# A change to a kernel

A Trainium2 kernel in Tile for eight cores. Each change is traced through the code before it is run; then its result is given, and at the end why.

## The inputs

From the reference program:

~~~python
D_MODEL = 1024
BATCH = 1
SEQ = 512
DEPTH = 1
N_MIXERS = 2
EPS = 1e-6
POOL_WINDOWS = (2, 4, 8, 16)
POOL_GROUPS = 4
POOL_GC = D_MODEL // POOL_GROUPS
MLSTM_HEADS = 8
MLSTM_DV = D_MODEL // MLSTM_HEADS
MLSTM_DQK = MLSTM_DV // 2
QK_W = MLSTM_HEADS * MLSTM_DQK
V_W = MLSTM_HEADS * MLSTM_DV
IN_W = 2 * QK_W + 2 * V_W + 2 * MLSTM_HEADS
CONV_K = 4
CHUNK = 64
N_GROUPS = 4
EXPERTS_PER_GROUP = 4
N_EXPERTS = N_GROUPS * EXPERTS_PER_GROUP
TOP_K = 2
D_FF_EXPERT = D_MODEL // 2
N_POOL = (DEPTH + N_MIXERS - 1) // N_MIXERS
N_MLSTM = DEPTH // N_MIXERS
kernel_name = "hybrid_pool_mlstm_hmoe"
_drawn_inputs = setup_float32
def setup_float32(seed: int = 0) -> dict:
    key = jax.random.key(0)
    ks = jax.random.split(key, 20)
    D = D_MODEL
    f32 = jnp.float32
    nrm = lambda k, shape, s: jax.random.normal(k, shape, f32) * s
    b_f = (jnp.tile(jnp.linspace(3.0, 6.0, MLSTM_HEADS, dtype=f32)[None], (N_MLSTM, 1))
           + nrm(ks[8], (N_MLSTM, MLSTM_HEADS), 0.1))
    return {
        "x": nrm(ks[0], (BATCH, SEQ, D), 1.0),
        "mix_norm": 1.0 + nrm(ks[1], (DEPTH, D), 0.02),
        "pool_w": nrm(ks[2], (N_POOL, POOL_GROUPS, POOL_GC, POOL_GC), POOL_GC ** -0.5),
        "pool_scale": 1.0 + nrm(ks[3], (N_POOL, D), 0.02),
        "w_in": nrm(ks[4], (N_MLSTM, D, IN_W), D ** -0.5),
        "conv_w": nrm(ks[5], (N_MLSTM, CONV_K, 2 * QK_W), CONV_K ** -0.5),
        "conv_b": nrm(ks[6], (N_MLSTM, 2 * QK_W), 0.01),
        "gate_bias_i": nrm(ks[7], (N_MLSTM, MLSTM_HEADS), 0.01),
        "gate_bias_f": b_f,
        "head_norm": 1.0 + nrm(ks[9], (N_MLSTM, V_W), 0.02),
        "w_out": nrm(ks[10], (N_MLSTM, V_W, D), V_W ** -0.5),
        "ffn_norm": 1.0 + nrm(ks[11], (DEPTH, D), 0.02),
        "w_group_router": nrm(ks[12], (DEPTH, D, N_GROUPS), D ** -0.5),
        "b_group_router": nrm(ks[13], (DEPTH, N_GROUPS), 0.01),
        "w_expert_router": nrm(ks[14], (DEPTH, D, N_EXPERTS), D ** -0.5),
        "b_expert_router": nrm(ks[15], (DEPTH, N_EXPERTS), 0.01),
        "w_gate": nrm(ks[16], (DEPTH, N_EXPERTS, D, D_FF_EXPERT), D ** -0.5),
        "w_up": nrm(ks[17], (DEPTH, N_EXPERTS, D, D_FF_EXPERT), D ** -0.5),
        "w_down": nrm(ks[18], (DEPTH, N_EXPERTS, D_FF_EXPERT, D), D_FF_EXPERT ** -0.5),
        "final_norm": 1.0 + nrm(ks[19], (D,), 0.02),
    }
def setup_float32(seed=0):
    import zlib
    import numpy as np
    out = dict(_drawn_inputs(seed))
    spreads = {}
    factors = {'b_group_router': 7.232,
     'b_expert_router': 19.464,
     'final_norm': 8.014,
     'pool_scale': 3.102,
     'ffn_norm': 3.166}
    for name, (base, spread) in spreads.items():
        noise = np.random.default_rng([zlib.crc32(name.encode()), seed]).standard_normal(out[name].shape)
        drawn = base * np.exp(spread * noise) if base else spread * noise
        out[name] = __import__('jax').numpy.asarray(drawn.astype(out[name].dtype))
    for name, factor in factors.items():
        out[name] = (out[name] * factor).astype(out[name].dtype)
    return out
def setup_inputs():
    return {k: jnp.asarray(v).astype(jnp.bfloat16) for k, v in setup_float32(0).items()}
~~~

## The kernel

This version passes the check below.

~~~python
import numpy as np
from concourse import bass, mybir
from concourse.libnrt import PhysicalAddress, logical_to_physical_core_id
from concourse.kernels.custom_comms.operand import get_peer_info
ALL = ("core_a", "core_b", "hbm")
BF = mybir.dt.bfloat16
F32 = mybir.dt.float32
ALU = mybir.AluOpType
ACTF = mybir.ActivationFunctionType
AX = mybir.AxisListType
POOL = mybir.EngineType.Pool
G8 = [list(range(8))]
D = 1024
T = 512
WINDOWS = (2, 4, 8, 16)
E = 96
EPS = 1e-6
def input_shard_spec():
    return {
        "w_gate": (None, ALL, None, None),
        "w_up": (None, ALL, None, None),
        "w_down": (None, ALL, None, None),
    }
def _phys(arm, r):
    lg = arm.logical - arm.logical % 8 + r
    p = logical_to_physical_core_id(lg, arm.node_id_4, trn_type="TRN2")
    return PhysicalAddress.from_phys(p % 128, node_id=arm.node_id_4)
def _peer(arm, r):
    return get_peer_info(arm.pa, _phys(arm, r))
def _incs(arm, senders):
    return sum(
        bin(get_peer_info(_phys(arm, r), arm.pa).peer_dma_mask).count("1") for r in senders
    )
def _pool_matrix():
    b = np.zeros((2, 80, 4, 64), np.float32)
    for first in range(2):
        base = 0 if first == 0 else 64
        for gi, w in enumerate(WINDOWS):
            for t in range(64):
                cnt = min(base + t + 1, w)
                for dt in range(w):
                    src = t - dt
                    if src >= 0:
                        b[first, src, gi, t] += 1.0 / cnt
                    elif first == 1:
                        b[first, 80 + src, gi, t] += 1.0 / cnt
                b[first, t, gi, t] -= 1.0
    sel = np.zeros((2, 80, 64), np.float32)
    sel[0, 0:64] = np.eye(64)
    sel[1, 16:80] = np.eye(64)
    b = b.reshape(2, 80, 256)
    b[1] = np.concatenate([b[1, 64:80], b[1, 0:64]], 0)
    return np.concatenate([b, sel], 2).reshape(2 * 80, 320)
def _consts_bf():
    c = np.zeros((128, 608), np.float32)
    c[:, 0:128] = np.triu(np.ones((128, 128)), 1)
    c[:, 128:256] = 1.0
    c[:, 256:352] = np.arange(1, 97)[None, :]
    c[:, 352:608] = (np.arange(2)[:, None, None] * 16 + np.zeros((1, 8, 1)) + np.arange(1, 17)[None, None, :]).reshape(1, 256)
    return c
def kernel(tc, ins, outs):
    import ml_dtypes
    nc = tc.nc
    out = outs[0][0]
    V, A, P, PE = nc.vector, nc.scalar, nc.gpsimd, nc.tensor
    x = ins["x"][0]
    cbf_d = nc.inline_tensor(_consts_bf().astype(ml_dtypes.bfloat16), name="cbf_d")
    id_d = nc.inline_tensor(np.eye(128).astype(ml_dtypes.bfloat16), name="id_d")
    b_d = nc.inline_tensor(_pool_matrix(), name="b_d")
    pid = nc.sync.partition_id()
    vpid = nc.vector.partition_id()
    with tc.sbuf_pool(name="sb", bufs=1) as sb, tc.psum_pool(name="ps", bufs=1) as ps, tc.manual_schedule():
        def bank(i, shape, dt, name):
            return ps.tile(shape, dt, name=name, tag=f"b{i}")
        mhalf = sb.tile([128, 1], F32, name="mhalf")
        wz = sb.tile([128, 512], BF, name="wz")
        xts = sb.tile([128, 8, 128], BF, name="xts")
        dummy = sb.tile([1, 1], F32, name="dummy")
        V.memset(wz[:], 1.0)
        V.memset(mhalf[:], -0.5)
        V.memset(xts[:, :, 80:128], 0.0)
        dmb = [None]
        def warm(n, b=7):
            if not n:
                return
            if dmb[0] is None or dmb[0][0] != b:
                dmb[0] = (b, bank(b, [128, 512], F32, f"dmb{b}"))
            for _ in range(n):
                PE.matmul(dmb[0][1][:], lhsT=wz[:, 0:128], rhs=wz[:], start=True, stop=True)
        ident_t = sb.tile([128, 128], BF, name="ident")
        A.dma_start(ident_t[:], id_d[:, :])
        ident = ident_t[:]
        pw = [sb.tile([128, 4, 256], BF, name=f"pw{h}") for h in range(2)]
        def ld_pw(q, h):
            q.dma_start(pw[h][:], ins["pool_w"][0][2 * h:2 * h + 2].rearrange("g (k p) d -> p (g k) d", p=128))
        ld_pw(A, 0)
        A.activation(dummy[:], mhalf[0:1, :], ACTF.Exp)
        vecs = sb.tile([24, 128], BF, name="vecs")
        wre = sb.tile([8, 128, 16], BF, name="wre")
        wrg = sb.tile([8, 128, 4], BF, name="wrg")
        rb = sb.tile([64, 20], BF, name="rb")
        P.dma_start(vecs[0:8, :], ins["ffn_norm"][0].rearrange("(k p) -> k p", p=128))
        P.dma_start(vecs[8:16, :], ins["pool_scale"][0].rearrange("(k p) -> k p", p=128))
        P.dma_start(vecs[16:24, :], ins["mix_norm"][0].rearrange("(k p) -> k p", p=128))
        P.dma_start(wre[:], ins["w_expert_router"][0].rearrange("(k p) e -> k p e", p=128))
        P.dma_start(wrg[:], ins["w_group_router"][0].rearrange("(k p) e -> k p e", p=128))
        notfirst = (pid + 7) // 8
        xt = sb.tile([80, D], BF, name="xt")
        nc.sync.dma_start(xt[:], x[bass.ds((pid * 64 + 433 - notfirst * 16) % 433, 80), :])
        b_sb = sb.tile([80, 320], F32, name="b_sb")
        nc.sync.dma_start(b_sb[:], b_d[bass.ds(notfirst * 80, 80), :])
        ld_pw(nc.sync, 1)
        scb = sb.tile([128, D], BF, name="scb")
        nc.sync.dma_start(scb[:], ins["pool_scale"][0:1, :].to_broadcast([128, D]))
        cbf = sb.tile([128, 608], BF, name="cbf")
        nc.sync.dma_start(cbf[:], cbf_d[:, :])
        ffnb = sb.tile([64, D], BF, name="ffnb")
        nc.sync.dma_start(ffnb[:], ins["ffn_norm"][0:1, :].to_broadcast([64, D]))
        ustrict = cbf[:, 0:128]
        ones = cbf[:, 128:256]
        iotae = cbf[:, 256:352]
        iotas = cbf[:, 352:608]
        wg_d, wu_d, wd_d = ins["w_gate"][0], ins["w_up"][0], ins["w_down"][0]
        wg = [[sb.tile([128, 4, 512], BF, name=f"wg{e}{h}") for h in range(2)] for e in range(2)]
        wu = [[sb.tile([128, 4, 512], BF, name=f"wu{e}{h}") for h in range(2)] for e in range(2)]
        wd = [[sb.tile([128, 4, 512], BF, name=f"wd{e}{h}") for h in range(2)] for e in range(2)]
        def ldw(t, src):
            nc.sync.dma_start(t[:], src.rearrange("(k p) f -> p k f", p=128))
        def ldh(t, src, h):
            ldw(t[h], src[h * 512:(h + 1) * 512, :])
        ldh(wg[0], wg_d[0], 0)
        ldh(wg[0], wg_d[0], 1)
        ldh(wu[0], wu_d[0], 0)
        ldh(wu[0], wu_d[0], 1)
        ldh(wg[1], wg_d[1], 0)
        PIECES = ((0, 512), (512, 256), (768, 256))
        xin = [sb.tile([128, 2, 512], BF, name=f"xin{h}") for h in range(2)]
        win = sb.tile([128, 2, 16], BF, name="win")
        yret = [sb.tile([128, 2, n], BF, name=f"yret{o}") for o, n in PIECES]
        fin = [sb.tile([64, 8, 256], BF, name=f"fin{h}") for h in range(4)]
        def rsq(dst, a, b, n, c=EPS):
            P.tensor_scalar(dst, a, b, c, op0=ALU.add, op1=ALU.add)
            P.tensor_tensor(dst, dst, mhalf[0:n, :], op=ALU.pow)
        warm(6)
        junk = sb.tile([128, 512], BF, name="junk")
        junk2 = sb.tile([128, 512], BF, name="junk2")
        ssx = sb.tile([80, 2], F32, name="ssx")
        rx = sb.tile([80, 1], F32, name="rx")
        bp = sb.tile([80, 320], BF, name="bp")
        bpf = sb.tile([80, 256], F32, name="bpf")
        A.activation(junk[0:80, :], xt[:, 0:512], ACTF.Square, scale=1 / 32, accum_out=ssx[:, 0:1])
        V.scalar_tensor_tensor(junk2[0:80, :], xt[:, 512:1024], 1 / 1024, xt[:, 512:1024],
                               op0=ALU.mult, op1=ALU.mult, accum_out=ssx[:, 1:2])
        rsq(rx[:], ssx[:, 0:1], ssx[:, 1:2], 80)
        pwt = [sb.tile([128, 4, 256], BF, name=f"pwt{h}") for h in range(2)]
        pwp = [bank(1 + hh, [128, 4, 256], BF, f"pwp{hh}") for hh in range(2)]
        def tr_pw(hh):
            for gd in range(4):
                g2, dd = gd // 2, gd % 2
                for kk in range(2):
                    PE.transpose(pwp[hh][:, gd, kk * 128:(kk + 1) * 128],
                                 pw[hh][:, g2 * 2 + kk, dd * 128:(dd + 1) * 128], ident)
        tr_pw(0)
        vep = bank(3, [128, 3, 8], BF, "vep")
        PE.transpose(vep[:].rearrange("p a b -> p (a b)"), vecs[:], ident[0:24, 0:24])
        xtp = bank(0, [128, 8, 80], BF, "xtp")
        for k in range(8):
            PE.transpose(xtp[:, k, :], xt[:, k * 128:(k + 1) * 128], ident[0:80, 0:80])
        wrp = bank(6, [128, 20, 8], BF, "wrp")
        for e in range(16):
            PE.transpose(wrp[:, 4 + e, :], wre[:, :, e], ident[0:8, 0:8])
        for e in range(4):
            PE.transpose(wrp[:, e, :], wrg[:, :, e], ident[0:8, 0:8])
        tr_pw(1)
        warm(0)
        A.copy(pwt[0][:], pwp[0][:])
        vc = sb.tile([128, 3, 8], F32, name="vc")
        V.tensor_copy(bp[:, 256:320], b_sb[:, 256:320])
        V.tensor_copy(vc[:], vep[:])
        V.tensor_tensor(vc[:, 1, :], vc[:, 1, :], vc[:, 0, :], op=ALU.mult)
        mixc = vc[:, 2, :]
        w1v = sb.tile([128, 2, 8, 20], F32, name="w1v")
        whl = sb.tile([128, 2, 8, 40], BF, name="whl")
        for a in (1, 0):
            V.tensor_tensor(w1v[:, a], wrp[:].rearrange("p e k -> p k e"),
                            vc[:, a, :].unsqueeze(2).to_broadcast([128, 8, 20]), op=ALU.mult)
        V.tensor_scalar(bp[:, 0:256], b_sb[:, 0:256], rx[:], None, op0=ALU.mult)
        V.tensor_copy(whl[:, :, :, 0:20], w1v[:])
        V.tensor_tensor(whl[:, :, :, 20:40], w1v[:], whl[:, :, :, 0:20], op=ALU.subtract)
        A.copy(xts[:, :, 0:80], xtp[:])
        A.copy(pwt[1][:], pwp[1][:])
        A.activation(bpf[:], b_sb[:, 0:256], ACTF.Copy, scale=rx[:])
        pws = [sb.tile([128, 2, 2, 256], BF, name=f"pws{h}") for h in range(2)]
        scb4 = scb[:].rearrange("p (g d) -> p g d", g=4).unsqueeze(2).to_broadcast([128, 4, 2, 256])
        def mk_pws(eng, h):
            eng.tensor_tensor(pws[h][:], pw[h][:].rearrange("p (g k) d -> p g k d", k=2),
                              scb4[:, 2 * h:2 * h + 2], op=ALU.mult)
        mk_pws(P, 1)
        P.dma_start(rb[:, 0:4], ins["b_group_router"][0:1, :].to_broadcast([64, 4]))
        P.dma_start(rb[:, 4:20], ins["b_expert_router"][0:1, :].to_broadcast([64, 16]))
        ptp = bank(3, [128, 8, 64], F32, "ptp")
        for k in range(8):
            PE.matmul(ptp[:, k, :], lhsT=xt[:, k * 128:(k + 1) * 128],
                      rhs=bp[:, (k // 2) * 64:(k // 2 + 1) * 64], start=True, stop=True)
        pts = sb.tile([128, 8, 64], BF, name="pts")
        V.tensor_tensor(pts[:], ptp[:], mixc.unsqueeze(2).to_broadcast([128, 8, 64]), op=ALU.mult)
        mk_pws(V, 0)
        hps = [bank(4 + h, [64, 512], F32, f"hps{h}") for h in range(2)]
        for h in range(2):
            PE.matmul(hps[h][:], lhsT=bp[:, 256:320], rhs=xt[:, h * 512:(h + 1) * 512], start=True, stop=False)
        mps = bank(6, [128, 8, 20], F32, "mps")
        for g in range(4):
            for kk in range(2):
                n = 0
                for dd in range(2):
                    for w in range(2):
                        PE.matmul(mps[:, g * 2 + kk, :],
                                  lhsT=pwt[g // 2][:, (g % 2) * 2 + dd, kk * 128:(kk + 1) * 128],
                                  rhs=whl[:, 1, g * 2 + dd, 20 * w:20 * w + 20], start=(n == 0), stop=(n == 3))
                        n += 1
        w2 = sb.tile([128, 8, 20], F32, name="w2")
        w2hl = sb.tile([128, 8, 40], BF, name="w2hl")
        V.tensor_tensor(w2[:], mps[:], mixc.unsqueeze(2).to_broadcast([128, 8, 20]), op=ALU.mult)
        V.tensor_copy(w2hl[:, :, 0:20], w2[:])
        V.tensor_tensor(w2hl[:, :, 20:40], w2[:], w2hl[:, :, 0:20], op=ALU.subtract)
        ups = bank(0, [128, 5, 40], F32, "ups")
        for k in range(8):
            PE.matmul(ups[:, 4, :], lhsT=xts[:, k, :], rhs=whl[:, 0, k, :], start=(k == 0), stop=(k == 7))
        ssh = sb.tile([64, 2], F32, name="ssh")
        for h in range(2):
            for g2 in range(2):
                for kk in range(2):
                    PE.matmul(hps[h][:, g2 * 256:(g2 + 1) * 256], lhsT=pts[:, (h * 2 + g2) * 2 + kk, :],
                              rhs=pws[h][:, g2, kk, :], start=False, stop=(g2 == 1 and kk == 1))
            A.activation(junk[0:64, :], hps[h][:], ACTF.Square, scale=1 / 32, accum_out=ssh[:, h:h + 1])
        rh = sb.tile([64, 1], F32, name="rh")
        rsq(rh[:], ssh[:, 0:1], ssh[:, 1:2], 64)
        for k in range(8):
            PE.matmul(ups[:, k // 2, :], lhsT=xts[:, k, :], rhs=w2hl[:, k, :], start=(k % 2 == 0), stop=(k % 2 == 1))
        us = sb.tile([80, 5, 20], F32, name="us")
        V.tensor_copy(us[:], ups[0:80, :, 20:40])
        V.tensor_tensor(us[:], ups[0:80, :, 0:20], us[:], op=ALU.add)
        lps = bank(2, [64, 20], F32, "lps")
        for g in range(5):
            PE.matmul(lps[:], lhsT=(bpf[:, g * 64:(g + 1) * 64] if g < 4 else b_sb[:, 256:320]),
                      rhs=us[:, g, :], start=(g == 0), stop=(g == 4))
        xn = sb.tile([64, D], BF, name="xn")
        lg = sb.tile([64, 20], F32, name="lg")
        def mk_xn(h):
            V.tensor_tensor(xn[:, h * 512:(h + 1) * 512], hps[h][:], ffnb[:, h * 512:(h + 1) * 512], op=ALU.mult)
        mk_xn(0)
        warm(0)
        V.scalar_tensor_tensor(lg[:], lps[:], rh[:], rb[:], op0=ALU.mult, op1=ALU.add)
        ngm = sb.tile([64, 1], F32, name="ngm")
        V.tensor_reduce(ngm[:], lg[:, 0:4], axis=AX.X, op=ALU.max, negate=True)
        gex = sb.tile([64, 4], F32, name="gex")
        gsum = sb.tile([64, 1], F32, name="gsum")
        A.activation(gex[:], lg[:, 0:4], ACTF.Exp, bias=ngm[:], accum_out=gsum[:])
        gneg = sb.tile([64, 4], F32, name="gneg")
        V.tensor_scalar(gneg[:], lg[:, 0:4], ngm[:], 0.0, op0=ALU.add, op1=ALU.is_lt)
        elm = sb.tile([64, 4, 4], F32, name="elm")
        V.scalar_tensor_tensor(elm[:], gneg[:].unsqueeze(2).to_broadcast([64, 4, 4]), -1e30,
                               lg[:, 4:20].rearrange("p (a b) -> p a b", a=4), op0=ALU.mult, op1=ALU.add)
        elf = elm[:].rearrange("p a b -> p (a b)")
        m8 = sb.tile([64, 8], F32, name="m8")
        pmx = sb.tile([64, 8], F32, name="pmx")
        V.tensor_reduce(pmx[:], elm[:].rearrange("p a (c b) -> p (a c) b", b=2), axis=AX.X, op=ALU.max)
        V.max(m8[:], elf)
        mask8 = sb.tile([64, 8], BF, name="mask8")
        V.tensor_scalar(mask8[:], pmx[:], m8[:, 1:2], None, op0=ALU.is_ge)
        nm1 = sb.tile([64, 1], F32, name="nm1")
        V.tensor_scalar(nm1[:], m8[:, 0:1], -1.0, None, op0=ALU.mult)
        mk_xn(1)
        pps = bank(0, [64, 8], F32, "pps")
        PE.matmul(pps[:], lhsT=ustrict[0:64, 0:64], rhs=mask8[:], start=True, stop=True)
        eex = sb.tile([64, 16], F32, name="eex")
        A.activation(eex[:], elf, ACTF.Exp, bias=nm1[:])
        pos8 = sb.tile([64, 8], BF, name="pos8")
        V.scalar_tensor_tensor(pos8[:], pps[:], 1.0, mask8[:], op0=ALU.add, op1=ALU.mult)
        pd = sb.tile([64, 2, 8, 16], BF, name="pd")
        V.tensor_tensor(pd[:], iotas[0:64, :].rearrange("p (j s q) -> p j s q", j=2, s=8),
                        pos8[:].unsqueeze(1).unsqueeze(3).to_broadcast([64, 2, 8, 16]), op=ALU.is_equal)
        pdr = sb.tile([64, 2, 128], BF, name="pdr")
        V.tensor_scalar(pdr[:].rearrange("p j s -> p (j s)"), pd[:].rearrange("p j s q -> p (j s q)"),
                        rh[:], None, op0=ALU.mult)
        e2 = sb.tile([64, 16], F32, name="e2")
        esum = sb.tile([64, 1], F32, name="esum")
        V.scalar_tensor_tensor(e2[:], elf, m8[:, 1:2], eex[:], op0=ALU.is_ge, op1=ALU.mult, accum_out=esum[:])
        rden = sb.tile([64, 1], F32, name="rden")
        V.tensor_tensor(rden[:], esum[:], gsum[:], op=ALU.mult)
        V.reciprocal(rden[:], rden[:])
        comb = sb.tile([64, 16], BF, name="comb")
        V.tensor_scalar(comb[:], e2[:], rden[:], None, op0=ALU.mult)
        def pdj(j):
            return pd[:, j].rearrange("p s q -> p (s q)")
        def a2a(cc, dst, src, sem):
            return cc.remote_dma_broadcast_einops(
                dst, src, remote_sem=sem, rearrange="R (S p) j c -> S (R p) j c", sizes={"p": 16})
        hf = sb.tile([64, D], F32, name="hf")
        wsnd = sb.tile([128, 2, 16], BF, name="wsnd")
        xsnd = [sb.tile([128, 2, 512], BF, name=f"xsnd{h}") for h in range(2)]
        pret = sb.tile([128, 2, 64], BF, name="pret")
        fnb = sb.tile([64, D], BF, name="fnb")
        idf = sb.tile([64, 64], F32, name="idf")
        with tc.collective(replica_groups=G8, shared_outs=[win[:], xin[0][:], xin[1][:]], sems=3, stream="disp") as cc:
            sps = [[bank((1, 2, 3, 6)[h * 2 + j], [128, 512], F32, f"sps{h}{j}") for j in range(2)] for h in range(2)]
            def disp(h):
                for j in range(2):
                    PE.matmul(sps[h][j][:], lhsT=pdr[:, j, :], rhs=xn[:, h * 512:(h + 1) * 512], start=True, stop=True)
            disp(0)
            wps = bank(0, [128, 2, 16], F32, "wps")
            for j in range(2):
                PE.matmul(wps[:, j, :], lhsT=pdj(j), rhs=comb[:], start=True, stop=True)
            disp(1)
            A.copy(xsnd[0][:, 0, :], sps[0][0][:])
            V.tensor_copy(wsnd[:], wps[:])
            V.tensor_copy(xsnd[0][:, 1, :], sps[0][1][:])
            i0 = a2a(cc, win[:], wsnd[:], cc.sems[0])
            i1 = a2a(cc, xin[0][:], xsnd[0][:], cc.sems[1])
            A.copy(xsnd[1][:, 0, :], sps[1][0][:])
            V.tensor_copy(xsnd[1][:, 1, :], sps[1][1][:])
            i2 = a2a(cc, xin[1][:], xsnd[1][:], cc.sems[2])
            V.tensor_copy(wg[1][1][0:1, 0, 0:1], xsnd[1][0:1, 1, 0:1])
            ldh(wg[1], wg_d[1], 1)
            ldh(wu[1], wu_d[1], 0)
            ldh(wu[1], wu_d[1], 1)
            for e, h in ((0, 0), (0, 1), (1, 0), (1, 1)):
                ldw(wd[e][h], wd_d[e][:, h * 512:(h + 1) * 512])
            nc.sync.dma_start(fnb[:], ins["final_norm"][:].unsqueeze(0).to_broadcast([64, D]))
            prp = bank(0, [128, 2, 64], BF, "prp")
            for j in range(2):
                PE.transpose(prp[:, j, :], pdj(j), ident[0:64, 0:64])
            A.copy(pret[:], prp[:])
            for h in range(2):
                A.copy(hf[:, h * 512:(h + 1) * 512], hps[h][:])
            V.tensor_copy(idf[:], ident[0:64, 0:64])
            warm(6)
            cc.wait_inc(cc.sems[0], i0, acquire=[win[:]])
            cc.wait_inc(cc.sems[1], i1, acquire=[xin[0][:]])
            cc.wait_inc(cc.sems[2], i2, acquire=[xin[1][:]])
        for h in range(4):
            P.memset(fin[h][:], 0.0)
        wm = win[:, :, bass.ds(vpid * 2, 2)]
        mk = sb.tile([128, 2, 2], BF, name="mk")
        V.tensor_scalar(mk[:], wm, 0.0, None, op0=ALU.is_gt)
        qps = bank(1, [128, 2, 2], F32, "qps")
        PE.matmul(qps[:, 0, :], lhsT=ustrict, rhs=mk[:, 0, :], start=True, stop=True)
        PE.matmul(qps[:, 1, :], lhsT=ustrict, rhs=mk[:, 1, :], start=True, stop=False)
        PE.matmul(qps[:, 1, :], lhsT=ones, rhs=mk[:, 0, :], start=False, stop=True)
        pos = sb.tile([128, 2, 2], BF, name="pos")
        V.scalar_tensor_tensor(pos[:], qps[:], 1.0, mk[:], op0=ALU.add, op1=ALU.mult)
        pg = sb.tile([128, 2, 2, E], BF, name="pg")
        V.tensor_tensor(pg[:], iotae.unsqueeze(1).unsqueeze(1).to_broadcast([128, 2, 2, E]),
                        pos[:].unsqueeze(3).to_broadcast([128, 2, 2, E]), op=ALU.is_equal)
        wmc = sb.tile([128, 2, 2], BF, name="wmc")
        V.tensor_copy(wmc[:], wm)
        xe = [sb.tile([128, 2, 2, E], BF, name=f"xe{kp}") for kp in range(4)]
        for kp in range(4):
            xps = bank(2 + kp, [128, 2, 2 * E], F32, f"xps{kp}")
            for k2 in range(2):
                k = kp * 2 + k2
                for j in range(2):
                    PE.matmul(xps[:, k2, :], lhsT=xin[k // 4][:, j, (k % 4) * 128:(k % 4 + 1) * 128],
                              rhs=pg[:, j].rearrange("p e s -> p (e s)"), start=(j == 0), stop=(j == 1))
            (A.copy if kp % 2 == 0 else V.tensor_copy)(
                xe[kp][:].rearrange("p k e s -> p k (e s)"), xps[:])
        wcp = bank(1, [E, 2], F32, "wcp")
        cps = bank(0, [E, 2, 2, 128], BF, "cps")
        for e in range(2):
            for j in range(2):
                PE.transpose(cps[:, e, j, :], pg[:, j, e, :], ident)
        for e in range(2):
            for j in range(2):
                PE.matmul(wcp[:, e:e + 1], lhsT=pg[:, j, e, :], rhs=wmc[:, j, e:e + 1], start=(j == 0), stop=(j == 1))
        wcol = sb.tile([E, 2], F32, name="wcol")
        V.tensor_scalar(wcol[:], wcp[:], 0.5, None, op0=ALU.mult)
        cmb = sb.tile([E, 2, 2, 128], BF, name="cmb")
        A.copy(cmb[:], cps[:])
        act = [[sb.tile([128, 2, E], BF, name=f"act{e}{fp}") for fp in range(2)] for e in range(2)]
        th = sb.tile([128, 2, 4, E], F32, name="th")
        t1 = sb.tile([128, 2, 4, E], F32, name="t1")
        for e in range(2):
            for fp in range(2):
                bb = ((6, 7), (2, 3))[fp] if e == 0 else ((0, 1), (6, 7))[fp]
                hg = bank(bb[0], [128, 2, E], F32, f"hg{e}{fp}")
                hu = bank(bb[1], [128, 2, E], F32, f"hu{e}{fp}")
                for dst, w in ((hg, wg[e]), (hu, wu[e])):
                    for f2 in range(2):
                        ft = fp * 2 + f2
                        for k in range(8):
                            PE.matmul(dst[:, f2, :], lhsT=w[k // 4][:, k % 4, ft * 128:(ft + 1) * 128],
                                      rhs=xe[k // 2][:, k % 2, e, :], start=(k == 0), stop=(k == 7))
                fs = slice(fp * 2, fp * 2 + 2)
                A.activation(th[:, e, fs], hg[:], ACTF.Tanh, scale=0.5)
                V.scalar_tensor_tensor(t1[:, e, fs], th[:, e, fs], 1.0, hg[:], op0=ALU.add, op1=ALU.mult)
                V.tensor_tensor(act[e][fp][:], t1[:, e, fs], hu[:], op=ALU.mult)
        ye = [[sb.tile([E, n], BF, name=f"ye{e}{o}") for o, n in PIECES] for e in range(2)]
        ysnd = [sb.tile([128, 2, n], BF, name=f"ysnd{o}") for o, n in PIECES]
        vpp = [None] * 3
        with tc.collective(replica_groups=G8, shared_outs=[t[:] for t in yret], sems=3, stream="ret") as cc:
            ysp = [None] * 3
            def down(e, o, n, b):
                yep = bank(b, [E, n], F32, f"yep{e}{o}")
                for q in range(4):
                    PE.matmul(yep[:], lhsT=act[e][q // 2][:, q % 2, :], rhs=wd[e][o // 512][:, q, o % 512:o % 512 + n],
                              start=(q == 0), stop=(q == 3))
                return yep
            def ev(eng, dst, src, e):
                if eng is A:
                    A.activation(dst, src, ACTF.Copy, scale=wcol[:, e:e + 1])
                else:
                    V.tensor_scalar(dst, src, wcol[:, e:e + 1], None, op0=ALU.mult)
            def comb_rows(e, i, js=(0, 1)):
                for j in js:
                    PE.matmul(ysp[i][j][:], lhsT=cmb[:, e, j, :], rhs=ye[e][i][:], start=(e == 0), stop=(e == 1))
            def send(i):
                V.tensor_copy(ysnd[i][:, 0, :], ysp[i][0][:])
                A.copy(ysnd[i][:, 1, :], ysp[i][1][:])
                return a2a(cc, yret[i][:], ysnd[i][:], cc.sems[i])
            def mk(i, j, b):
                return bank(b, [128, PIECES[i][1]], F32, f"ysp{i}{j}")
            ya = down(0, 0, 512, 4)
            ev(A, ye[0][0][:], ya[:], 0)
            yb = down(0, 512, 512, 5)
            ev(V, ye[0][1][:], yb[:, 0:256], 0)
            ev(V, ye[0][2][:], yb[:, 256:512], 0)
            ysp[0] = [mk(0, 0, 0), mk(0, 1, 1)]
            ysp[1] = [mk(1, 0, 2), mk(1, 1, 3)]
            ya = down(1, 0, 512, 6)
            ev(A, ye[1][0][:], ya[:], 1)
            comb_rows(0, 0)
            comb_rows(0, 1)
            yb = down(1, 512, 256, 4)
            ev(V, ye[1][1][:], yb[:], 1)
            ysp[2] = [mk(2, 0, 7), None]
            comb_rows(0, 2, (0,))
            yc = down(1, 768, 256, 5)
            comb_rows(1, 0)
            ev(A, ye[1][2][:], yc[:], 1)
            i0 = send(0)
            ysp[2][1] = mk(2, 1, 6)
            comb_rows(0, 2, (1,))
            comb_rows(1, 1)
            comb_rows(1, 2)
            i1 = send(1)
            i2 = send(2)
            for i, (o, n) in enumerate(PIECES):
                vpp[i] = bank((0, 1, 5)[i], [64, n], F32, f"vp{i}")
                PE.matmul(vpp[i][:], lhsT=idf[:], rhs=hf[:, o:o + n], start=True, stop=False)
            warm(0, b=4)
            cc.wait_inc(cc.sems[0], i0, acquire=[yret[0][:]])
            cc.wait_inc(cc.sems[1], i1, acquire=[yret[1][:]])
            cc.wait_inc(cc.sems[2], i2, acquire=[yret[2][:]])
        ssv = sb.tile([64, 4], F32, name="ssv")
        rv = sb.tile([64, 1], F32, name="rv")
        rva = sb.tile([64, 1], F32, name="rva")
        vf = [sb.tile([64, n], F32, name=f"vf{o}") for o, n in PIECES]
        for i, (o, n) in enumerate(PIECES):
            for j in range(2):
                PE.matmul(vpp[i][:], lhsT=pret[:, j, :], rhs=yret[i][:, j, :], start=False, stop=(j == 1))
        A.activation(junk[0:64, 0:512], vpp[0][:], ACTF.Square, scale=1 / 32, accum_out=ssv[:, 0:1])
        A.activation(junk[0:64, 0:256], vpp[1][:], ACTF.Square, scale=1 / 32, accum_out=ssv[:, 1:2])
        V.tensor_tensor(vf[0][:], vpp[0][:], fnb[:, 0:512], op=ALU.mult)
        P.tensor_scalar(rva[:], ssv[:, 0:1], ssv[:, 1:2], EPS, op0=ALU.add, op1=ALU.add)
        A.activation(junk[0:64, 0:256], vpp[2][:], ACTF.Square, scale=1 / 32, accum_out=ssv[:, 2:3])
        V.tensor_tensor(vf[1][:], vpp[1][:], fnb[:, 512:768], op=ALU.mult)
        rsq(rv[:], ssv[:, 2:3], rva[:], 64, 0.0)
        V.tensor_tensor(vf[2][:], vpp[2][:], fnb[:, 768:1024], op=ALU.mult)
        with tc.collective(replica_groups=G8, shared_outs=[f[:] for f in fin], sems=4, stream="fin") as cc:
            V.tensor_scalar(fin[0][:, 0, :], vf[0][:, 0:256], rv[:], None, op0=ALU.mult)
            A.activation(fin[1][:, 0, :], vf[0][:, 256:512], ACTF.Copy, scale=rv[:])
            V.tensor_scalar(fin[2][:, 0, :], vf[1][:], rv[:], None, op0=ALU.mult)
            A.activation(fin[3][:, 0, :], vf[2][:], ACTF.Copy, scale=rv[:])
            for arm in tc.SwitchCoreId([POOL], n=128):
                r = arm.logical % 8
                if r:
                    pr = _peer(arm, 0)
                    for h in range(4):
                        cc.remote_dma(fin[h][:, r, :], fin[h][:, 0, :], remote_sem=cc.sems[h], pid=pr.peer_pid,
                                      routing_id=pr.peer_routing_id, dma_engine_mask=pr.peer_dma_mask)
                else:
                    cc.wait_entry_barrier(synchronizes=[f[:] for f in fin])
                    for h in range(4):
                        cc.wait_inc(cc.sems[h], _incs(arm, range(1, 8)), acquire=[fin[h][:]])
        for h in range(4):
            nc.sync.dma_start(out[:, h * 256:(h + 1) * 256].rearrange("(r p) c -> p r c", r=8), fin[h][:])
~~~

## The check

Each version is built for the chip and then run in the instruction-level simulator with its race detector on. The run must end, and the outputs must be finite and agree with the reference within bounds. A version can fail by a data race, a semaphore race, a deadlock, NaN or inf, wrong values, a read of memory that it has not written, or a refusal by the build. The simulator fills memory that was never written with NaN and refuses most reads of bytes that still belong to an earlier tile. Tile gives a tile its slot at its first write; tiles of one tag take their slots in the order in which the code first writes them, while other ready work may be reordered; a deadlock over slots is found when the kernel is built. The race detector takes semaphore waits and drains, with what follows from them, as order. Queue order serves between TensorE's matmuls and transposes, except in the row-tile case below; on another engine it does not order a compute instruction's write after an earlier compute instruction's read, whatever the distance. It also counts as data races, when nothing orders them, two engines on one PSUM bank and 32-partition quadrant, reads included; two matmuls from different row tiles of one tiling mode into one bank and quadrant; and two Pool instructions in which different Q7 cores both read or both write the same 16 partitions, the cores being counted from each operand's start partition. A wait on an engine's compute instruction covers its earlier compute instructions. Most reads of SBUF or PSUM bytes last written under another tensor's name are refused, padding included.

## Change 1, to the kernel above

~~~diff
--- before.py
+++ after.py
@@ -96,22 +96,24 @@
         ld_pw(A, 0)
         A.activation(dummy[:], mhalf[0:1, :], ACTF.Exp)
         vecs = sb.tile([24, 128], BF, name="vecs")
-        wre = sb.tile([8, 128, 16], BF, name="wre")
         wrg = sb.tile([8, 128, 4], BF, name="wrg")
         rb = sb.tile([64, 20], BF, name="rb")
+        wr = sb.tile([128, 8, 20], BF, name="wr")
+        P.dma_start(wrg[:], ins["w_group_router"][0].rearrange("(k p) e -> k p e", p=128))
         P.dma_start(vecs[0:8, :], ins["ffn_norm"][0].rearrange("(k p) -> k p", p=128))
         P.dma_start(vecs[8:16, :], ins["pool_scale"][0].rearrange("(k p) -> k p", p=128))
         P.dma_start(vecs[16:24, :], ins["mix_norm"][0].rearrange("(k p) -> k p", p=128))
-        P.dma_start(wre[:], ins["w_expert_router"][0].rearrange("(k p) e -> k p e", p=128))
-        P.dma_start(wrg[:], ins["w_group_router"][0].rearrange("(k p) e -> k p e", p=128))
+        P.dma_start(rb[:, 0:4], ins["b_group_router"][0:1, :].to_broadcast([64, 4]))
+        P.dma_start(rb[:, 4:20], ins["b_expert_router"][0:1, :].to_broadcast([64, 16]))
         notfirst = (pid + 7) // 8
         xt = sb.tile([80, D], BF, name="xt")
         nc.sync.dma_start(xt[:], x[bass.ds((pid * 64 + 433 - notfirst * 16) % 433, 80), :])
         b_sb = sb.tile([80, 320], F32, name="b_sb")
         nc.sync.dma_start(b_sb[:], b_d[bass.ds(notfirst * 80, 80), :])
-        ld_pw(nc.sync, 1)
         scb = sb.tile([128, D], BF, name="scb")
         nc.sync.dma_start(scb[:], ins["pool_scale"][0:1, :].to_broadcast([128, D]))
+        A.dma_start(wr[:, :, 4:20], ins["w_expert_router"][0].rearrange("(k p) e -> p k e", p=128))
+        ld_pw(nc.sync, 1)
         cbf = sb.tile([128, 608], BF, name="cbf")
         nc.sync.dma_start(cbf[:], cbf_d[:, :])
         ffnb = sb.tile([64, D], BF, name="ffnb")
@@ -139,7 +141,7 @@
         yret = [sb.tile([128, 2, n], BF, name=f"yret{o}") for o, n in PIECES]
         fin = [sb.tile([64, 8, 256], BF, name=f"fin{h}") for h in range(4)]
         def rsq(dst, a, b, n, c=EPS):
-            P.tensor_scalar(dst, a, b, c, op0=ALU.add, op1=ALU.add)
+            V.tensor_scalar(dst, a, b, c, op0=ALU.add, op1=ALU.add)
             P.tensor_tensor(dst, dst, mhalf[0:n, :], op=ALU.pow)
         warm(6)
         junk = sb.tile([128, 512], BF, name="junk")
@@ -162,52 +164,48 @@
                                  pw[hh][:, g2 * 2 + kk, dd * 128:(dd + 1) * 128], ident)
         tr_pw(0)
         vep = bank(3, [128, 3, 8], BF, "vep")
+        wrp = bank(6, [128, 4, 8], BF, "wrp")
         PE.transpose(vep[:].rearrange("p a b -> p (a b)"), vecs[:], ident[0:24, 0:24])
+        for e in range(4):
+            PE.transpose(wrp[:, e, :], wrg[:, :, e], ident[0:8, 0:8])
         xtp = bank(0, [128, 8, 80], BF, "xtp")
         for k in range(8):
             PE.transpose(xtp[:, k, :], xt[:, k * 128:(k + 1) * 128], ident[0:80, 0:80])
-        wrp = bank(6, [128, 20, 8], BF, "wrp")
-        for e in range(16):
-            PE.transpose(wrp[:, 4 + e, :], wre[:, :, e], ident[0:8, 0:8])
-        for e in range(4):
-            PE.transpose(wrp[:, e, :], wrg[:, :, e], ident[0:8, 0:8])
-        tr_pw(1)
-        warm(0)
         A.copy(pwt[0][:], pwp[0][:])
         vc = sb.tile([128, 3, 8], F32, name="vc")
-        V.tensor_copy(bp[:, 256:320], b_sb[:, 256:320])
         V.tensor_copy(vc[:], vep[:])
         V.tensor_tensor(vc[:, 1, :], vc[:, 1, :], vc[:, 0, :], op=ALU.mult)
         mixc = vc[:, 2, :]
+        V.tensor_copy(bp[:, 256:320], b_sb[:, 256:320])
+        V.tensor_copy(wr[:, :, 0:4], wrp[:].rearrange("p e k -> p k e"))
         w1v = sb.tile([128, 2, 8, 20], F32, name="w1v")
         whl = sb.tile([128, 2, 8, 40], BF, name="whl")
         for a in (1, 0):
-            V.tensor_tensor(w1v[:, a], wrp[:].rearrange("p e k -> p k e"),
-                            vc[:, a, :].unsqueeze(2).to_broadcast([128, 8, 20]), op=ALU.mult)
+            V.tensor_tensor(w1v[:, a], wr[:], vc[:, a, :].unsqueeze(2).to_broadcast([128, 8, 20]), op=ALU.mult)
         V.tensor_scalar(bp[:, 0:256], b_sb[:, 0:256], rx[:], None, op0=ALU.mult)
+        A.copy(xts[:, :, 0:80], xtp[:])
         V.tensor_copy(whl[:, :, :, 0:20], w1v[:])
         V.tensor_tensor(whl[:, :, :, 20:40], w1v[:], whl[:, :, :, 0:20], op=ALU.subtract)
-        A.copy(xts[:, :, 0:80], xtp[:])
-        A.copy(pwt[1][:], pwp[1][:])
-        A.activation(bpf[:], b_sb[:, 0:256], ACTF.Copy, scale=rx[:])
         pws = [sb.tile([128, 2, 2, 256], BF, name=f"pws{h}") for h in range(2)]
         scb4 = scb[:].rearrange("p (g d) -> p g d", g=4).unsqueeze(2).to_broadcast([128, 4, 2, 256])
         def mk_pws(eng, h):
             eng.tensor_tensor(pws[h][:], pw[h][:].rearrange("p (g k) d -> p g k d", k=2),
                               scb4[:, 2 * h:2 * h + 2], op=ALU.mult)
-        mk_pws(P, 1)
-        P.dma_start(rb[:, 0:4], ins["b_group_router"][0:1, :].to_broadcast([64, 4]))
-        P.dma_start(rb[:, 4:20], ins["b_expert_router"][0:1, :].to_broadcast([64, 16]))
+        mk_pws(P, 0)
+        hps = [bank(4 + h, [64, 512], F32, f"hps{h}") for h in range(2)]
+        for h in range(2):
+            PE.matmul(hps[h][:], lhsT=bp[:, 256:320], rhs=xt[:, h * 512:(h + 1) * 512], start=True, stop=False)
+        warm(1)
         ptp = bank(3, [128, 8, 64], F32, "ptp")
         for k in range(8):
             PE.matmul(ptp[:, k, :], lhsT=xt[:, k * 128:(k + 1) * 128],
                       rhs=bp[:, (k // 2) * 64:(k // 2 + 1) * 64], start=True, stop=True)
+        tr_pw(1)
+        A.copy(pwt[1][:], pwp[1][:])
+        A.activation(bpf[:], b_sb[:, 0:256], ACTF.Copy, scale=rx[:])
         pts = sb.tile([128, 8, 64], BF, name="pts")
         V.tensor_tensor(pts[:], ptp[:], mixc.unsqueeze(2).to_broadcast([128, 8, 64]), op=ALU.mult)
-        mk_pws(V, 0)
-        hps = [bank(4 + h, [64, 512], F32, f"hps{h}") for h in range(2)]
-        for h in range(2):
-            PE.matmul(hps[h][:], lhsT=bp[:, 256:320], rhs=xt[:, h * 512:(h + 1) * 512], start=True, stop=False)
+        mk_pws(V, 1)
         mps = bank(6, [128, 8, 20], F32, "mps")
         for g in range(4):
             for kk in range(2):
@@ -227,7 +225,7 @@
         for k in range(8):
             PE.matmul(ups[:, 4, :], lhsT=xts[:, k, :], rhs=whl[:, 0, k, :], start=(k == 0), stop=(k == 7))
         ssh = sb.tile([64, 2], F32, name="ssh")
-        for h in range(2):
+        for h in (1, 0):
             for g2 in range(2):
                 for kk in range(2):
                     PE.matmul(hps[h][:, g2 * 256:(g2 + 1) * 256], lhsT=pts[:, (h * 2 + g2) * 2 + kk, :],
@@ -237,6 +235,10 @@
         rsq(rh[:], ssh[:, 0:1], ssh[:, 1:2], 64)
         for k in range(8):
             PE.matmul(ups[:, k // 2, :], lhsT=xts[:, k, :], rhs=w2hl[:, k, :], start=(k % 2 == 0), stop=(k % 2 == 1))
+        xn = sb.tile([64, D], BF, name="xn")
+        def mk_xn(h):
+            V.tensor_tensor(xn[:, h * 512:(h + 1) * 512], hps[h][:], ffnb[:, h * 512:(h + 1) * 512], op=ALU.mult)
+        mk_xn(1)
         us = sb.tile([80, 5, 20], F32, name="us")
         V.tensor_copy(us[:], ups[0:80, :, 20:40])
         V.tensor_tensor(us[:], ups[0:80, :, 0:20], us[:], op=ALU.add)
@@ -244,12 +246,9 @@
         for g in range(5):
             PE.matmul(lps[:], lhsT=(bpf[:, g * 64:(g + 1) * 64] if g < 4 else b_sb[:, 256:320]),
                       rhs=us[:, g, :], start=(g == 0), stop=(g == 4))
-        xn = sb.tile([64, D], BF, name="xn")
         lg = sb.tile([64, 20], F32, name="lg")
-        def mk_xn(h):
-            V.tensor_tensor(xn[:, h * 512:(h + 1) * 512], hps[h][:], ffnb[:, h * 512:(h + 1) * 512], op=ALU.mult)
         mk_xn(0)
-        warm(0)
+        warm(4)
         V.scalar_tensor_tensor(lg[:], lps[:], rh[:], rb[:], op0=ALU.mult, op1=ALU.add)
         ngm = sb.tile([64, 1], F32, name="ngm")
         V.tensor_reduce(ngm[:], lg[:, 0:4], axis=AX.X, op=ALU.max, negate=True)
@@ -270,7 +269,6 @@
         V.tensor_scalar(mask8[:], pmx[:], m8[:, 1:2], None, op0=ALU.is_ge)
         nm1 = sb.tile([64, 1], F32, name="nm1")
         V.tensor_scalar(nm1[:], m8[:, 0:1], -1.0, None, op0=ALU.mult)
-        mk_xn(1)
         pps = bank(0, [64, 8], F32, "pps")
         PE.matmul(pps[:], lhsT=ustrict[0:64, 0:64], rhs=mask8[:], start=True, stop=True)
         eex = sb.tile([64, 16], F32, name="eex")
@@ -296,12 +294,11 @@
         def a2a(cc, dst, src, sem):
             return cc.remote_dma_broadcast_einops(
                 dst, src, remote_sem=sem, rearrange="R (S p) j c -> S (R p) j c", sizes={"p": 16})
-        hf = sb.tile([64, D], F32, name="hf")
+        hf = sb.tile([64, D], BF, name="hf")
         wsnd = sb.tile([128, 2, 16], BF, name="wsnd")
         xsnd = [sb.tile([128, 2, 512], BF, name=f"xsnd{h}") for h in range(2)]
         pret = sb.tile([128, 2, 64], BF, name="pret")
         fnb = sb.tile([64, D], BF, name="fnb")
-        idf = sb.tile([64, 64], F32, name="idf")
         with tc.collective(replica_groups=G8, shared_outs=[win[:], xin[0][:], xin[1][:]], sems=3, stream="disp") as cc:
             sps = [[bank((1, 2, 3, 6)[h * 2 + j], [128, 512], F32, f"sps{h}{j}") for j in range(2)] for h in range(2)]
             def disp(h):
@@ -333,8 +330,7 @@
             A.copy(pret[:], prp[:])
             for h in range(2):
                 A.copy(hf[:, h * 512:(h + 1) * 512], hps[h][:])
-            V.tensor_copy(idf[:], ident[0:64, 0:64])
-            warm(6)
+            warm(2)
             cc.wait_inc(cc.sems[0], i0, acquire=[win[:]])
             cc.wait_inc(cc.sems[1], i1, acquire=[xin[0][:]])
             cc.wait_inc(cc.sems[2], i2, acquire=[xin[1][:]])
@@ -434,19 +430,19 @@
             ev(V, ye[1][1][:], yb[:], 1)
             ysp[2] = [mk(2, 0, 7), None]
             comb_rows(0, 2, (0,))
+            comb_rows(1, 0)
             yc = down(1, 768, 256, 5)
-            comb_rows(1, 0)
-            ev(A, ye[1][2][:], yc[:], 1)
             i0 = send(0)
             ysp[2][1] = mk(2, 1, 6)
+            comb_rows(1, 1)
+            ev(A, ye[1][2][:], yc[:], 1)
             comb_rows(0, 2, (1,))
-            comb_rows(1, 1)
             comb_rows(1, 2)
             i1 = send(1)
             i2 = send(2)
             for i, (o, n) in enumerate(PIECES):
                 vpp[i] = bank((0, 1, 5)[i], [64, n], F32, f"vp{i}")
-                PE.matmul(vpp[i][:], lhsT=idf[:], rhs=hf[:, o:o + n], start=True, stop=False)
+                PE.matmul(vpp[i][:], lhsT=ident[0:64, 0:64], rhs=hf[:, o:o + n], start=True, stop=False)
             warm(0, b=4)
             cc.wait_inc(cc.sems[0], i0, acquire=[yret[0][:]])
             cc.wait_inc(cc.sems[1], i1, acquire=[yret[1][:]])
@@ -470,7 +466,7 @@
             V.tensor_scalar(fin[0][:, 0, :], vf[0][:, 0:256], rv[:], None, op0=ALU.mult)
             A.activation(fin[1][:, 0, :], vf[0][:, 256:512], ACTF.Copy, scale=rv[:])
             V.tensor_scalar(fin[2][:, 0, :], vf[1][:], rv[:], None, op0=ALU.mult)
-            A.activation(fin[3][:, 0, :], vf[2][:], ACTF.Copy, scale=rv[:])
+            P.tensor_scalar(fin[3][:, 0, :], vf[2][:], rv[:], None, op0=ALU.mult)
             for arm in tc.SwitchCoreId([POOL], n=128):
                 r = arm.logical % 8
                 if r:
~~~

### Trace

1. The diff, in order.
 - Router loads: `wre` goes. `wr` [128,8,20] BF comes, with columns 4:20 loaded on the ACT queue. The `wrg`, `vecs` and `rb` loads are reordered on Pool, and `ld_pw(nc.sync, 1)` comes later.
 - `rsq`: its first op moves from Pool to VectorE.
 - Transposes: `wrp` shrinks to [128,4,8] in bank 6. `tr_pw(1)` (bank 2) and its evacuation move after `ptp` (bank 3).
 - V copies the group columns into `wr`, and `w1v` reads `wr`.
 - `mk_pws` swaps engines. The first `hps` matmuls (banks 4, 5) come earlier, with `warm(1)` in bank 7.
 - The h loop runs (1, 0). `mk_xn(1)` moves up, and warm counts change.
 - `hf` becomes BF and `idf` goes; the seed matmul uses `ident`.
 - In the return collective, `comb_rows` and `ev` are reordered.
 - `fin[3][:, 0, :]` is written by Pool.

2. Is every byte of `wr` written before `w1v` reads it? The DMA fills `wr[:, :, 4:20]` from "(k p) e -> p k e", shape [128,8,16] on both sides, with a contiguous last dim of 32 bytes. `V.tensor_copy(wr[:, :, 0:4], wrp[:].rearrange("p e k -> p k e"))` fills the other 4 of each 20. For k=0 that is elements 0..3 and 4..19; for k=3, 60..63 and 64..79; for k=7, 140..143 and 144..159. There is no gap and no shared element. Tile makes V wait on the DMA for the full read. Partition is dim 0 in the destination, and the DMA is issued from ACT without a cast.

3. `wrp` is BF and each transpose writes 8 elements, starting at 16-byte multiples. That is an even count and aligned, which suits the paired-slot rule in the Trainium skill's "PSUM — Partial Sum Buffer". The lhs `wrg[:, :, e]` is [8,128], giving [128,8]. The values match the old columns 0:4.

4. Does moving the first op of `rsq` leave an illegal operand or a circular wait? `V.tensor_scalar(dst, a, b, c, ...)` takes [n,1] F32 input, one F32 pointer scalar and an immediate, all from partition 0. For `rx`, V first writes `ssx[:, 1:2]`, waits for ACT's `ssx[:, 0:1]`, then Pool does the pow. For `rh` it waits for both ACT squares. For `rv` it waits for Pool's `rva`, which needs only ACT's `ssv`. None of those producers waits on the V instruction itself, so no cycle arises.

5. PSUM tags in first-write order.
 - Bank 0: `xtp`, `ups`, `pps`, `wps`, `prp`.
 - Bank 2: `pwp1`, `lps`. `pwp1` is first written at `tr_pw(1)`, now after `ptp`, and is read by `A.copy(pwt[1][:], pwp[1][:])`, ahead of `lps`.
 - Bank 3: `vep`, `ptp`. V reads `vep` into `vc`, which needs nothing later.
 - Bank 6: `wrp`, `mps`. The V copy frees `wrp`.
 - Bank 7 holds the one `dmb7` tile until `hg`/`hu`. Every later nonzero warm precedes the experts.
 
 ACT's order is `pwt[0]`, `xts`, `pwt[1]`, `bpf`. `pwt[1]` waits for PE, whose `ptp` waits for `bp`, whose `rx` waits for the early square. None of these waits for a later ACT instruction. `mps` reads `pwt[1]` from g=2, after the copy.

6. Do the early `hps` matmuls lose their partial sums? They start both banks over 512 columns, then `start=False` adds follow. Between them come only banks 7, 3, 2, 6 and 0, so no other start clears bits in banks 4 or 5. They read `bp[:, 256:320]`, which V wrote earlier. With h = 1 then 0, indices are pts 4..7 with `pws[1]`, then pts 0..3 with `pws[0]`; `ssh` columns follow h. `mk_pws(P, 0)` and `mk_pws(V, 1)` both come before the use. The last value of h is not used later.

7. `mk_xn(1)` reads bank 5, which ACT's square also reads. V's instruction before it, the first op of `rsq(rh)`, already waits for both squares, so the two engines do not meet in the bank. `ffnb` is loaded in full. `mk_xn(0)` follows, and `disp(0)` and `disp(1)` read finished halves. Later `A.copy(hf...)` reads the banks behind V's reads through Tile's bank tracking.

8. `hf` is written 512 columns at a time by ACT as BF, and the seed uses `ident[0:64, 0:64]` BF with `hf` BF: both operands have one dtype, and [64,64] by [64,n] gives [64,n]. The seed rounds the residual by at most about one part in 512, once, and accumulation stays F32 in PSUM. Routing does not read `hf`, so no expert choice changes. The final factor near 8 scales values and error alike.

9. Return collective. First writes by bank, b2/b3 (`ysp10`/`ysp11`) apart:
 - b4: `yep00`, then `yep1512`; b5: `yep0512`, then `yep1768`, then `vp2`.
 - b6: `yep10`, then `ysp21`; b7: `ysp20`.
 - b0/b1: `ysp00`/`ysp01`, then `vp0`/`vp1`.
 
 `comb_rows(1, 0)` needs `ye[1][0]`, evacuated earlier by ACT. `down(1, 768, 256, 5)` needs V's two evacuations of `yb`. `send(0)` reads finished groups. On ACT, `ev(A, ye[1][2][:], yc[:], 1)` follows the copy in `send(0)`; `yc` is ahead of both in PE order. `comb_rows(0, 2, (1,))` opens b6 after `ya` was read, and `comb_rows(1, 2)` follows the `ye[1][2]` evacuation. Each `ysp` gets e=0 start and e=1 stop once. No cycle remains.

10. Pool writing `fin[3][:, 0, :]`: SBUF F32 in, F32 pointer scalar, BF out, no PSUM operand. Could the Pool-issued remote DMA read it early? The Trainium skill's "GPSIMD Engine Reference" says consecutive Pool instructions are no barrier across cores, so a completion wait is needed. The source `fin[h][:, 0, :]` is a tracked tile, and Tile generates the semaphore for the read after the write; the same tracking covers the earlier `P.memset(fin[h][:], 0.0)`. All Pool operands start at partition 0, so each Q7 core keeps its own 16 partitions. Remote rows r = 1..7 do not overlap row 0.

11. Space falls: `wre` (4096 bytes a partition), `idf` (256) and half of `hf` (2048) go, while `wr` adds 320. No semaphore count changes; the `sems` and `wait_inc` lines stand.

12. No fault was found. The riskiest new access is Pool's write of `fin[3][:, 0, :]` ahead of the Pool-issued remote DMA, closed by Tile's tracking of the tile named as that DMA's source. Next is the split `wr`, closed by the disjoint columns 0:4 and 4:20. The remaining doubt is the rounding of `hf`, which is small. The forecast is a pass.

Verdict before the run: it passes the check (chance of passing: 88 in 100).

### Result

The version passed the check.

## Why change 1 passed

A near version read memory that it had not written, or went out of bounds:

~~~text
concourse.bass_interp.WorkerFailure: Worker process crashed during simulation: 1 (exit code 1), 2 (exit code 1), 3 (exit code 1), 4 (exit code 1), 5 (exit code 1), 6 (exit code 1), 7 (exit code 1), 8 (exit code 1)
Worker 1 raised RuntimeError: Attempt to read data for psum tensor pwp1_188 (id: 3) accessed memory that's uninitialized
(The other workers' errors are in this exception's `raised`, and on stderr.)
~~~

From that version to this one:

~~~diff
--- before.py
+++ after.py
@@ -187,6 +187,4 @@
         V.tensor_copy(whl[:, :, :, 0:20], w1v[:])
         V.tensor_tensor(whl[:, :, :, 20:40], w1v[:], whl[:, :, :, 0:20], op=ALU.subtract)
-        A.copy(pwt[1][:], pwp[1][:])
-        A.activation(bpf[:], b_sb[:, 0:256], ACTF.Copy, scale=rx[:])
         pws = [sb.tile([128, 2, 2, 256], BF, name=f"pws{h}") for h in range(2)]
         scb4 = scb[:].rearrange("p (g d) -> p g d", g=4).unsqueeze(2).to_broadcast([128, 4, 2, 256])
@@ -204,4 +202,6 @@
                       rhs=bp[:, (k // 2) * 64:(k // 2 + 1) * 64], start=True, stop=True)
         tr_pw(1)
+        A.copy(pwt[1][:], pwp[1][:])
+        A.activation(bpf[:], b_sb[:, 0:256], ACTF.Copy, scale=rx[:])
         pts = sb.tile([128, 8, 64], BF, name="pts")
         V.tensor_tensor(pts[:], ptp[:], mixc.unsqueeze(2).to_broadcast([128, 8, 64]), op=ALU.mult)
~~~

The move most likely to break is `tr_pw(1)`, which now comes after `ptp`. Its output `pwp1` (bank 2) has one consumer, `A.copy(pwt[1][:], pwp[1][:])`, and that copy must come later in the code. In this version it stands directly below `tr_pw(1)`.

The near version kept the copy, with the `bpf` activation, above the `pws` tiles, while `tr_pw(1)` was already below `ptp`. When the copy was traced, nothing had written `pwp1`, so there was no write for it to wait on. The run stopped with "Attempt to read data for psum tensor pwp1_188 (id: 3) accessed memory that's uninitialized". The message names the tensor, and the reader is this copy, since no other line reads `pwp[1]`.

The rule comes from the code and the message: a dependency is recorded from the accesses written so far, so a read written above its producer is not delayed to it. The starting kernel was safe because `tr_pw(1)` stood above the copy. Here each later step follows its source: eight transposes write 4 × 256 BF elements (2048 bytes, all of `pwp1`), ACT copies them, and `mps` reads `pwt[1]` from g = 2. The moved `bpf` still precedes the `lps` matmuls. A simulator pass settles nothing about a chip; not run there.

The trace in hindsight. Step 5 decided it: it places `pwp1`'s first write at `tr_pw(1)`, its read at the copy, and the `mps` use from g = 2, and it finds no cycle on ACT. Step 12 instead ranked the Pool write of `fin[3][:, 0, :]` as riskiest; the near version's run shows that the order of copy and transpose was the more fragile point. Recounted: `wr` 320 bytes, `wre` 4096, `idf` 256, half of `hf` 2048; the bank lists and `wr` indices hold. One figure is false: in step 8, BF keeps 8 significant bits, so rounding `hf` costs up to about one part in 256, not 512. The step's conclusion, one small rounding with F32 accumulation, does not depend on that figure. The pass settles the open doubt on `hf` rounding within this check, and the tracking that steps 2 and 10 assume. No step rested on left-out lines.

To carry over. When a block that fills a PSUM tile is moved later in Tile code, check that every line reading that tile, here the evacuation copy, still stands below it.
